# A change to a kernel

A Trainium2 kernel in raw Bass for eight cores. Each change is traced through the code before it is run; then its result is given, and at the end why.

## The reference

~~~python
import math
import jax, jax.numpy as jnp
from jax import lax
import numpy as np
D_MODEL = 1024
BATCH = 8
SEQ = 4096
DEPTH = 1
DEC_BATCH = 2
DEC_SEQ = 16384
PAST_LEN = 128
ATTN_WIDTH = D_MODEL // 2
CONV_WIDTH = D_MODEL - ATTN_WIDTH
HEAD_DIM = 64
N_ATTN_HEADS = ATTN_WIDTH // HEAD_DIM
ATTN_CONFIGS = ((128, 1), (512, 4), (2048, 16))
BLK = 64
CONV_K = 3
D_FF = ((int(math.ceil(8 * D_MODEL / 3)) + 255) // 256) * 256
IN_WIDTH = 3 * ATTN_WIDTH + 3 * CONV_WIDTH
ALPHA = (2.0 * DEPTH) ** 0.25
BETA = (8.0 * DEPTH) ** -0.25
LN_EPS = 1e-5
NEG = -1e30
kernel_name = "hymba_dilated_attn_shortconv_deepnorm_encoder"
def _alibi_slopes():
    return jnp.asarray(np.array([2.0 ** (-8.0 * (h + 1) / N_ATTN_HEADS) for h in range(N_ATTN_HEADS)], dtype=np.float32))
def _layernorm(x, g, b):
    xf = x.astype(jnp.float32)
    mu = jnp.mean(xf, axis=-1, keepdims=True)
    var = jnp.mean(jnp.square(xf - mu), axis=-1, keepdims=True)
    y = (xf - mu) * lax.rsqrt(var + LN_EPS) * g.astype(jnp.float32) + b.astype(jnp.float32)
    return y.astype(x.dtype)
def _rmsnorm(x, g):
    xf = x.astype(jnp.float32)
    y = xf * lax.rsqrt(jnp.mean(jnp.square(xf), axis=-1, keepdims=True) + LN_EPS) * g.astype(jnp.float32)
    return y.astype(x.dtype)
def _dilated_band_attention(q, k, v, window, dilation, slopes):
    B, S, H, Dh = q.shape
    d = dilation
    half = window // (2 * d)
    n = S // d
    nb = -(-n // BLK)
    n_pad = nb * BLK
    def to_sub(t):
        return t.reshape(B, n, d, H, Dh).transpose(0, 2, 1, 3, 4)
    qs = jnp.pad(to_sub(q), ((0, 0), (0, 0), (0, n_pad - n), (0, 0), (0, 0)))
    qs = qs.reshape(B, d, nb, BLK, H, Dh)
    pad_kv = ((0, 0), (0, 0), (BLK, n_pad - n + BLK), (0, 0), (0, 0))
    kp = jnp.pad(to_sub(k), pad_kv)
    vp = jnp.pad(to_sub(v), pad_kv)
    kb = jnp.concatenate([kp[:, :, o:o + n_pad].reshape(B, d, nb, BLK, H, Dh) for o in (0, BLK, 2 * BLK)], axis=3)
    vb = jnp.concatenate([vp[:, :, o:o + n_pad].reshape(B, d, nb, BLK, H, Dh) for o in (0, BLK, 2 * BLK)], axis=3)
    s = jnp.einsum('bdnqhc,bdnkhc->bdnhqk', qs, kb, preferred_element_type=jnp.float32) * (1.0 / math.sqrt(Dh))
    qi = jnp.arange(nb)[:, None] * BLK + jnp.arange(BLK)[None, :]
    kj = jnp.arange(nb)[:, None] * BLK - BLK + jnp.arange(3 * BLK)[None, :]
    rel = jnp.abs(qi[:, :, None] - kj[:, None, :])
    valid = ((kj >= 0) & (kj < n))[:, None, :] & (rel <= half)
    dist = (rel * d).astype(jnp.float32)
    bias = -slopes[None, :, None, None] * dist[:, None]
    s = jnp.where(valid[:, None], s + bias, NEG)
    m = jnp.max(s, axis=-1, keepdims=True)
    p = jnp.exp(s - m)
    den = jnp.sum(p, axis=-1, keepdims=True)
    lse = (m + jnp.log(den))[..., 0]
    o = jnp.einsum('bdnhqk,bdnkhc->bdnqhc', p / den, vb.astype(jnp.float32))
    o = o.reshape(B, d, n_pad, H, Dh)[:, :, :n].transpose(0, 2, 1, 3, 4).reshape(B, S, H, Dh)
    lse = lse.transpose(0, 1, 2, 4, 3).reshape(B, d, n_pad, H)[:, :, :n].transpose(0, 2, 1, 3).reshape(B, S, H)
    return o, lse
def _mixed_dilated_attention(q, k, v):
    slopes = _alibi_slopes()
    outs, lses = [], []
    for window, dilation in ATTN_CONFIGS:
        o, l = _dilated_band_attention(q, k, v, window, dilation, slopes)
        outs.append(o)
        lses.append(l)
    w = jax.nn.softmax(jnp.stack(lses, axis=-1), axis=-1)
    o = sum(outs[i] * w[..., i:i + 1] for i in range(len(ATTN_CONFIGS)))
    return o.astype(q.dtype)
def _short_conv(u, gate_b, gate_c, conv_w):
    h = gate_c * u
    hp = jnp.pad(h, ((0, 0), (1, 1), (0, 0)))
    c = conv_w[0] * hp[:, :-2] + conv_w[1] * hp[:, 1:-1] + conv_w[2] * hp[:, 2:]
    return gate_b * c
def _layer(x, w_in, conv_w, g_attn, g_conv, w_o, ln1_g, ln1_b, w_gate, w_up, w_down, ln2_g, ln2_b):
    B, S, _ = x.shape
    p = x @ w_in
    A = ATTN_WIDTH
    C = CONV_WIDTH
    q = p[..., 0:A].reshape(B, S, N_ATTN_HEADS, HEAD_DIM)
    k = p[..., A:2 * A].reshape(B, S, N_ATTN_HEADS, HEAD_DIM)
    v = p[..., 2 * A:3 * A].reshape(B, S, N_ATTN_HEADS, HEAD_DIM)
    u = p[..., 3 * A:3 * A + C]
    gate_b = p[..., 3 * A + C:3 * A + 2 * C]
    gate_c = p[..., 3 * A + 2 * C:3 * A + 3 * C]
    attn = _mixed_dilated_attention(q, k, v).reshape(B, S, A)
    conv = _short_conv(u, gate_b, gate_c, conv_w)
    mix = jnp.concatenate([_rmsnorm(attn, g_attn), _rmsnorm(conv, g_conv)], axis=-1) @ w_o
    x = _layernorm(ALPHA * x + mix, ln1_g, ln1_b)
    ffn = (jax.nn.silu(x @ w_gate) * (x @ w_up)) @ w_down
    x = _layernorm(ALPHA * x + ffn, ln2_g, ln2_b)
    return x
def setup_inputs(seed: int = 0) -> dict:
    key = jax.random.key(seed)
    ks = jax.random.split(key, 16)
    f32 = jnp.float32
    nrm = lambda k, s: jax.random.normal(k, s, dtype=f32)
    return {
        "x_prompt": nrm(ks[0], (BATCH, SEQ, D_MODEL)),
        "x_sample": nrm(ks[1], (DEC_BATCH, DEC_SEQ, D_MODEL)),
        "w_in": nrm(ks[2], (D_MODEL, IN_WIDTH)) * D_MODEL ** -0.5,
        "conv_w": nrm(ks[3], (CONV_K, CONV_WIDTH)) * CONV_K ** -0.5,
        "g_attn": 1.0 + 0.02 * nrm(ks[4], (ATTN_WIDTH,)),
        "g_conv": 1.0 + 0.02 * nrm(ks[5], (CONV_WIDTH,)),
        "w_o": nrm(ks[6], (D_MODEL, D_MODEL)) * (D_MODEL ** -0.5) * BETA,
        "ln1_g": 1.0 + 0.02 * nrm(ks[7], (D_MODEL,)),
        "ln1_b": 0.02 * nrm(ks[8], (D_MODEL,)),
        "w_gate": nrm(ks[9], (D_MODEL, D_FF)) * D_MODEL ** -0.5,
        "w_up": nrm(ks[10], (D_MODEL, D_FF)) * D_MODEL ** -0.5,
        "w_down": nrm(ks[11], (D_FF, D_MODEL)) * (D_FF ** -0.5) * BETA,
        "ln2_g": 1.0 + 0.02 * nrm(ks[12], (D_MODEL,)),
        "ln2_b": 0.02 * nrm(ks[13], (D_MODEL,)),
    }
def reference(x_prompt, x_sample, w_in, conv_w, g_attn, g_conv, w_o, ln1_g, ln1_b, w_gate, w_up, w_down, ln2_g, ln2_b):
    y_prompt = x_prompt
    y_sample = x_sample
    for _ in range(DEPTH):
        y_prompt = _layer(y_prompt, w_in, conv_w, g_attn, g_conv, w_o, ln1_g, ln1_b, w_gate, w_up, w_down, ln2_g, ln2_b)
        y_sample = _layer(y_sample, w_in, conv_w, g_attn, g_conv, w_o, ln1_g, ln1_b, w_gate, w_up, w_down, ln2_g, ln2_b)
    return (y_prompt, y_sample)
~~~

## The kernel

This version passes the check below. Parts that the changes do not touch are left out, as marked.

~~~python
import math
from contextlib import ExitStack
import numpy as np
import concourse.bass as bass
import concourse.mybir as mybir
from concourse.bass_utils import run_bass_kernel_spmd
F32 = mybir.dt.float32
BF16 = mybir.dt.bfloat16
ALU = mybir.AluOpType
AF = mybir.ActivationFunctionType
D = 1024
DFF = 2816
NF = DFF // 128
NOWN = 8192
WIN = 6144
HALO = 1024
ALPHA = 2.0 ** 0.25
LN_EPS = 1e-5
NEGB = -30000.0
NMB = 117
# ... lines 21 to 24 left out
        self.eng = eng
# ... lines 26 to 31 left out
class Prog:
    ENGS = ("tensor", "vector", "scalar", "gpsimd", "sync")
    def __init__(self, nc, es, dma_keys):
# ... lines 35 to 39 left out
        self.esem = {e: es.enter_context(nc.semaphore("pe_" + e)) for e in self.ENGS}
        self.dsem = {k: es.enter_context(nc.semaphore("dq_%d" % i)) for i, k in enumerate(dma_keys)}
# ... lines 42 to 47 left out
    def op(self, eng, fn, reads=(), writes=(), dma=None):
        o = _Op(eng, fn)
        deps = []
        for r in reads:
            w = self.last_w.get(r)
            if w is not None:
                deps.append(w)
        for wk in writes:
            w = self.last_w.get(wk)
            if w is not None:
                deps.append(w)
            deps.extend(self.readers.get(wk, ()))
        if self.barrier_deps[eng]:
            deps.extend(self.barrier_deps[eng])
            self.barrier_deps[eng] = []
        seen = set()
        for d in deps:
            if id(d) in seen:
                continue
            seen.add(id(d))
            if d.dma_key is None and d.eng == "tensor" and eng == "tensor" and dma is None:
                continue
            o.deps.append(d)
            d.signal = True
        if dma is not None:
            o.dma_key = dma
            self.dma_counts[dma] += 1
            o.dma_ord = self.dma_counts[dma]
            o.signal = True
            self.last_dma[dma] = o
        self.pending[eng].append(o)
        self.last_op[eng] = o
        for r in reads:
            self.readers.setdefault(r, []).append(o)
        for wk in writes:
            self.last_w[wk] = o
            self.readers[wk] = []
        self.nops += 1
        return o
    def flush(self, final=False):
# ... lines 88 to 102 left out
        def run(en, eng):
            waited = self.waited[en]
            for o in pend[en]:
                need = {}
                for d in o.deps:
                    if d.dma_key is not None:
                        key, val, sem = ("d", d.dma_key), 16 * d.dma_ord, dsem[d.dma_key]
                    else:
                        key, val, sem = ("e", d.eng), d.ordinal, esem[d.eng]
# ... lines 112 to 114 left out
                for key, (val, sem) in need.items():
# ... lines 116 to 118 left out
                    eng.wait_ge(sem, val)
# ... lines 120 to 122 left out
                elif o.signal:
                    inst.then_inc(esem[o.eng], 1)
            if final:
                for k, n in self.dma_counts.items():
                    if n and waited.get(("d", k), 0) < 16 * n and en in ("sync",):
                        eng.wait_ge(dsem[k], 16 * n)
# ... lines 129 to 148 left out
        for e in self.ENGS:
            self.barrier_deps[e] = list(bar)
def sl(start, n, step=1):
    return slice(start, start + (n - 1) * step + 1, step)
def build_nc(phases=("1a", "1b", "2"), dbg=False):
    SK = "ExternalOutput" if dbg else "Internal"
    nc = bass.Bass("TRN2", target_bir_lowering=False)
    dt = nc.dram_tensor
    xo = dt("xo", [NOWN, D], F32, kind="ExternalInput").ap()
    xh = dt("xh", [2 * HALO, D], F32, kind="ExternalInput").ap()
    mb_d = dt("mb", [128, 2 * NMB], F32, kind="ExternalInput").ap()
    etab_d = dt("etab", [128, 3 * 4 * 512], F32, kind="ExternalInput").ap()
    ident_d = dt("ident", [128, 128], F32, kind="ExternalInput").ap()
    w_in_d = dt("w_in", [D, 3 * D], F32, kind="ExternalInput").ap()
    w_o_d = dt("w_o", [D, D], F32, kind="ExternalInput").ap()
    w_gate_d = dt("w_gate", [D, DFF], F32, kind="ExternalInput").ap()
    w_up_d = dt("w_up", [D, DFF], F32, kind="ExternalInput").ap()
    w_down_d = dt("w_down", [DFF, D], F32, kind="ExternalInput").ap()
    cw_d = dt("cw", [128, 12], F32, kind="ExternalInput").ap()
    gcol_d = dt("gcol", [128, 8], F32, kind="ExternalInput").ap()
    lnp_d = dt("lnp", [128, 4 * D], F32, kind="ExternalInput").ap()
    lncol_d = dt("lncol", [128, 16], F32, kind="ExternalInput").ap()
    yo = dt("yo", [NOWN, D], F32, kind="ExternalOutput").ap()
    qs = dt("qs", [4, 128, NOWN], BF16, kind=SK).ap()
    ks = dt("ks", [4, 128, 2 * WIN], BF16, kind=SK).ap()
    vs = dt("vs", [4, 128, 2 * WIN], BF16, kind=SK).ap()
    ys = dt("ys", [4, 128, NOWN], BF16, kind=SK).ap()
# ... lines 176 to 186 stand in the diff
        identb = top.enter_context(nc.sbuf_tensor("identb", [128, 128], BF16))
        mbt = top.enter_context(nc.sbuf_tensor("mbt", [128, 2 * NMB], F32))
        cwt = top.enter_context(nc.sbuf_tensor("cwt", [128, 12], F32))
        gct = top.enter_context(nc.sbuf_tensor("gct", [128, 8], F32))
        lnc = top.enter_context(nc.sbuf_tensor("lnc", [128, 16], F32))
        def PS(b):
            return ("ps", b)
        P.op("sync", lambda e: e.dma_start(out=identf[:], in_=ident_d), writes=["identf"], dma="c_id")
        P.op("sync", lambda e: e.dma_start(out=mbt[:], in_=mb_d), writes=["mbt"], dma="c_mb")
        P.op("sync", lambda e: e.dma_start(out=cwt[:], in_=cw_d), writes=["cwt"], dma="c_cw")
        P.op("sync", lambda e: e.dma_start(out=gct[:], in_=gcol_d), writes=["gct"], dma="c_gc")
        P.op("sync", lambda e: e.dma_start(out=lnc[:], in_=lncol_d), writes=["lnc"], dma="c_lc")
        P.op("vector", lambda e: e.tensor_copy(out=identb[:], in_=identf[:]), reads=["identf"], writes=["identb"])
        with ExitStack() as s1:
          if "1a" in phases:
            sb = lambda name, shape, dtp: s1.enter_context(nc.sbuf_tensor("a_" + name, shape, dtp))
            ps = [s1.enter_context(nc.psum_tensor("psa%d" % i, [128, 512], F32)) for i in range(8)]
            win = sb("win", [128, 8, 3 * D], BF16)
            xt = [sb("xt%d" % i, [128, D], F32) for i in range(8)]
# ... lines 206 to 214 left out
            for cb in (1, 2, 0, 5, 3, 4):
                P.op("gpsimd", (lambda cb: lambda e: e.dma_start(out=win[:, :, cb * 512:(cb + 1) * 512], in_=w_in_d[:, cb * 512:(cb + 1) * 512].rearrange("(k p) n -> p k n", p=128)))(cb),
                     writes=[("win", cb), "win_ser"], dma="c_win")
            for f in range(NF if "nowgu" not in phases else 0):
                for g, wsrc in enumerate((w_gate_d, w_up_d)):
                    src = wsrc[:, f * 128:(f + 1) * 128].rearrange("(k p) n -> p k n", p=128)
                    dst = wgu[f, :, g * 1024:(g + 1) * 1024].rearrange("p (k n) -> p k n", k=8)
# ... lines 222 to 229 left out
            cnt = {"xt": 0, "st": 0, "tpb": 0, "pjb": 0, "gcs": 0, "yst": 0, "alt": 0}
# ... lines 231 to 236 left out
            def conv_finalize(c, n, slot_h, slot_g):
# ... lines 238 to 254 left out
                g0 = c * 4096 + (n - 2) * 512
# ... lines 256 to 272 left out
            def xload(ti):
                if ti >= len(all_tiles):
                    return
                c_, n_ = all_tiles[ti]
                src_, r0_ = tile_src(c_, n_)
                for tt in range(4):
                    xs = (ti * 4 + tt) % 8
# ... lines 280 to 284 left out
            for c in range(2 if "notiles" not in phases else 0):
# ... lines 286 to 293 left out
                for n in tiles:
                    own = 2 <= n <= 9
                    if own:
                        src, r0 = xo, c * 4096 + (n - 2) * 512
                    elif n < 2:
                        src, r0 = xh, n * 512
                    else:
                        src, r0 = xh, HALO + (n - 10) * 512
# ... lines 302 to 304 left out
                    for tt in range(4):
                        xs = (ti * 4 + tt) % 8
# ... lines 307 to 324 left out
                    for kind, j in groups:
# ... lines 326 to 334 left out
                        if kind == "q":
                            dst = qs[j, :, c * 4096 + (n - 2) * 512: c * 4096 + (n - 1) * 512]
                        elif kind == "k":
                            dst = ks[j, :, c * WIN + n * 512: c * WIN + (n + 1) * 512]
                        else:
                            dst = vs[j, :, c * WIN + n * 512: c * WIN + (n + 1) * 512]
                        P.op("sync", (lambda dst, ss: lambda e: e.dma_start(out=dst, in_=st[ss][:]))(dst, ss),
                             reads=[("st", ss)], dma="st%d" % ss)
                    if need_uc:
                        for j in range(4):
# ... lines 345 to 354 left out
                            bu = 2 + cnt["pjb"] % 6
                            cnt["pjb"] += 1
                            col0 = 1536 + j * 128
                            for k in range(8):
                                P.op("tensor", (lambda b, k, col0, xTs: lambda e: e.matmul(ps[b][:, :], lhsT=win[:, k, col0:col0 + 128], rhs=xT[xTs][:, k, :], start=(k == 0), stop=(k == 7)))(bu, k, col0, xTs),
                                     reads=[("win", col0 // 512)] + [("xT", xTs, t_, k // 4) for t_ in range(4)], writes=[PS(bu)])
                            P.op("vector", (lambda hs, j, b, gsl: lambda e: e.tensor_tensor(out=hb[hs][:, j, 1:513], in0=ps[b][:, :], in1=gcs[gsl][:], op=ALU.mult))(hs, j, bu, gsl),
                                 reads=[("gcs", gsl)], writes=[PS(bu), ("hb", hs, j)])
                            if own:
                                bg = 2 + cnt["pjb"] % 6
                                cnt["pjb"] += 1
                                col0 = 2048 + j * 128
                                for k in range(8):
                                    P.op("tensor", (lambda b, k, col0, xTs: lambda e: e.matmul(ps[b][:, :], lhsT=win[:, k, col0:col0 + 128], rhs=xT[xTs][:, k, :], start=(k == 0), stop=(k == 7)))(bg, k, col0, xTs),
                                         reads=[("win", col0 // 512)] + [("xT", xTs, t_, k // 4) for t_ in range(4)], writes=[PS(bg)])
                                P.op("scalar", (lambda gs, j, b: lambda e: e.activation(out=gbb[gs][:, j, :], in_=ps[b][:, :], func=AF.Copy))(gs, j, bg),
                                     writes=[PS(bg), ("gbb", gs, j)])
                        hkeys = [("hb", hs, j) for j in range(4)]
                        if prev_h is not None and prev_h[0] == n - 1:
# ... lines 374 to 376 left out
                            P.op("vector", (lambda hs, ph: lambda e: e.tensor_copy(out=hb[ph][:, :, 513:514], in_=hb[hs][:, :, 1:2]))(hs, ph),
                                 reads=hkeys, writes=[("hbg", ph)])
                            if 2 <= n - 1 <= 9:
                                conv_finalize(c, n - 1, ph, (n - 1) % 2)
                        else:
                            P.op("vector", (lambda hs: lambda e: e.memset(hb[hs][:, :, 0:1], 0.0))(hs), writes=[("hbg", hs)])
                        prev_h = (n, hs)
                        if c == 0 and n == 9:
# ... lines 385 to 390 stand in the diff
            ps = [None] * 8
            for i in (0, 1, 4, 5, 6, 7):
                ps[i] = s2.enter_context(nc.psum_tensor("psb%d" % i, [128, 512], F32))
            psb16 = {i: s2.enter_context(nc.psum_tensor("psh%d" % i, [128, 1024], BF16)) for i in (2, 3)}
            et = sb("et", [128, 3 * 4, 2, 256], BF16)
            Qp = [sb("Qp%d" % i, [128, 2, 4096], BF16) for i in range(2)]
            Kp = [sb("Kp%d" % i, [128, WIN], BF16) for i in range(2)]
# ... lines 398 to 403 left out
            P.op("gpsimd", lambda e: e.dma_start(out=et[:].rearrange("p a h n -> p (a h n)"), in_=etab_d), writes=["et"], dma="c_et")
# ... lines 405 to 409 left out
            bsmall = "bsmall" in phases
# ... lines 411 to 478 left out
            def back(u, U):
                vsl, psl = u % 8, u % 8
                c0, N, jj, ntile, d, Q, q0, di = U["c0"], U["N"], U["jj"], U["ntile"], U["d"], U["Q"], U["q0"], U["di"]
                for h2, pacc in ((0, U["pa"]), (1, U["pb"])):
                    P.op("tensor", (lambda pacc, h2, vsl, psl, c0, N, jj, ntile: lambda e: e.matmul(
                        ps[pacc][:, c0:c0 + N], lhsT=Va[vsl][:, h2 * 128:(h2 + 1) * 128], rhs=PT[psl][:, h2, 0:N],
                        start=(jj == 0), stop=(jj == ntile - 1), skip_group_check=True))(pacc, h2, vsl, psl, c0, N, jj, ntile),
                        reads=[("Va", vsl), ("VaO", vsl), ("PT", psl)], writes=[PS(pacc)])
                if U["last_of_blk"]:
                    for h2, pacc in ((0, U["pa"]), (1, U["pb"])):
                        if di == 0:
                            P.op("vector", (lambda h2, pacc, q0, Q, d: lambda e: e.tensor_copy(out=acc[h2][:, sl(q0, Q, d)], in_=ps[pacc][:, 0:Q]))(h2, pacc, q0, Q, d),
                                 writes=[PS(pacc), ("acc", h2)])
                        else:
                            P.op("vector", (lambda h2, pacc, q0, Q, d: lambda e: e.tensor_tensor(out=acc[h2][:, sl(q0, Q, d)], in0=ps[pacc][:, 0:Q], in1=acc[h2][:, sl(q0, Q, d)], op=ALU.add))(h2, pacc, q0, Q, d),
                                 writes=[PS(pacc), ("acc", h2)])
                if U["last_of_hp"]:
                    c, hp = U["c"], U["hp"]
                    asl = U["lp"]
                    for cc in range(4):
                        csl = slice(cc * 1024, (cc + 1) * 1024)
                        P.op("scalar", (lambda csl: lambda e: e.activation(out=rec[0:64, :], in_=acc[0][64:128, csl], func=AF.Ln))(csl), reads=[("acc", 0)], writes=["recA"])
                        P.op("scalar", lambda e: e.activation(out=rec[0:64, :], in_=rec[0:64, :], func=AF.Exp, scale=-1.0), writes=["recA"])
                        P.op("vector", (lambda asl, csl: lambda e: e.tensor_tensor(out=At[asl][0:64, csl], in0=acc[0][0:64, csl], in1=rec[0:64, :], op=ALU.mult))(asl, csl),
                             reads=[("acc", 0), "recA"], writes=[("At", asl)])
                        P.op("scalar", (lambda csl: lambda e: e.activation(out=rec[64:128, :], in_=acc[1][0:64, csl], func=AF.Ln))(csl), reads=[("acc", 1)], writes=["recB"])
                        P.op("scalar", lambda e: e.activation(out=rec[64:128, :], in_=rec[64:128, :], func=AF.Exp, scale=-1.0), writes=["recB"])
                        P.op("vector", (lambda asl, csl: lambda e: e.tensor_tensor(out=At[asl][64:128, csl], in0=acc[1][64:128, csl], in1=rec[64:128, :], op=ALU.mult))(asl, csl),
                             reads=[("acc", 1), "recB"], writes=[("At", asl)])
                    P.op("sync", (lambda asl, hp, c: lambda e: e.dma_start(out=ats[hp, :, c * 4096:(c + 1) * 4096], in_=At[asl][:]))(asl, hp, c),
                         reads=[("At", asl)], dma="at%d" % asl)
            SKEW = 4
            for i in range(len(units) + SKEW):
                if i < len(units):
                    front(i, units[i])
# ... lines 514 to 557 stand in the diff
            def tick():
                for it_ in deferred:
                    it_[0] -= 1
                due = [it_ for it_ in deferred if it_[0] <= 0]
# ... lines 562 to 729 stand in the diff
        P.flush(final=True)
    return nc
def _etab():
    slopes = np.array([2.0 ** (-8.0 * (h + 1) / 8) for h in range(8)], dtype=np.float64)
    a = np.arange(128)[:, None]
    b = np.arange(256)[None, :]
    band = ((b - a) >= 0) & ((b - a) <= 128)
# ... lines 737 to 743 left out
def _maskbias(valid):
    mb = np.zeros((128, 2 * NMB), dtype=np.float32)
    a = np.arange(128)
    for c in range(2):
        col = c * NMB
        for d, (k00, ntile) in zip(CFG, ((960, 33), (192, 9), (0, 3))):
            for r in range(d):
                for j in range(ntile):
                    w = (k00 + 128 * j + a) * d + r
                    mb[:, col] = np.where(valid[c][w], 0.0, NEGB)
                    col += 1
        assert col == (c + 1) * NMB
    return mb
_NC_CACHE = {}
def kernel(x_prompt, x_sample, w_in, conv_w, g_attn, g_conv, w_o, ln1_g, ln1_b, w_gate, w_up, w_down, ln2_g, ln2_b):
# ... lines 759 to 763 left out
    cw = f32(np.asarray(conv_w).reshape(3, 4, 128).transpose(2, 1, 0).reshape(128, 12))
    gcol = f32(np.concatenate([np.asarray(g_attn), np.asarray(g_conv)]).reshape(8, 128).T)
    lnp = f32(np.broadcast_to(np.stack([np.asarray(ln1_g), np.asarray(ln1_b), np.asarray(ln2_g), np.asarray(ln2_b)]).reshape(1, 4 * D), (128, 4 * D)))
# ... lines 767 to 770 left out
    for c in range(8):
        s, qd = c // 4, c % 4
        own0 = 4096 * qd
        xo = np.concatenate([x_prompt[c], x_sample[s, own0:own0 + 4096]], axis=0)
# ... lines 775 to 792 left out
    for c in range(8):
        yo = np.asarray(res.results[c]["yo"], dtype=np.float32)
# ... lines 795 to 798 left out
~~~

## The check

Each version is built for the chip and then run in the instruction-level simulator with its race detector on. The run must end, and the outputs must be finite and agree with the reference within bounds. A version can fail by a data race, a semaphore race, a deadlock, NaN or inf, wrong values, a read of memory that it has not written, or a refusal by the build. The simulator fills memory that was never written with NaN and refuses most reads of bytes that still belong to an earlier tile.

## Change 1, to the kernel above

~~~diff
--- before.py
+++ after.py
@@ -176,11 +176,11 @@
     ats = dt("ats", [4, 128, NOWN], BF16, kind=SK).ap()
     wgu = dt("wgu", [NF, 128, 2 * 8 * 128], BF16, kind=SK).ap()
     dma_keys = (["xt%d" % i for i in range(8)] + ["st%d" % i for i in range(12)] + ["yst0", "yst1", "zero"]
-                + ["c_%s" % n for n in ("mb", "et", "id", "cw", "gc", "ln", "win", "wo", "wo2", "wd", "lc")]
+                + ["c_%s" % n for n in ("mb", "et", "id", "cw", "gc", "ln", "win", "wo", "wo2", "lc")]
                 + ["wgu_c%d" % i for i in range(4)]
                 + ["ld_q0", "ld_q1", "ld_k0", "ld_k1", "ld_v0", "ld_v1", "at0", "at1"]
-                + ["a2_0", "a2_1", "y2_0", "y2_1", "x2_0", "x2_1", "x2_2", "x2_3", "wr0", "wr1", "wr2", "wr3",
-                   "o2_0", "o2_1"])
+                + ["a2_0", "y2_0", "x2_0", "x2_1", "x2_2", "wr0", "wr1", "wr2", "wr3",
+                   "o2_0", "o2_1"] + ["c_wd%d" % i for i in range(NF // 2)])
     with ExitStack() as top:
         P = Prog(nc, top, dma_keys)
         identf = top.enter_context(nc.sbuf_tensor("identf", [128, 128], F32))
@@ -385,6 +385,15 @@
                             P.op("vector", (lambda hs: lambda e: e.memset(hb[hs][:, :, 513:514], 0.0))(hs), writes=[("hbg", hs)])
                             conv_finalize(c, 9, hs, 9 % 2)
             P.flush()
+        wo = top.enter_context(nc.sbuf_tensor("c_wo", [128, 8, D], BF16))
+        wr = [top.enter_context(nc.sbuf_tensor("c_wr%d" % i, [128, 2, 8, 128], BF16)) for i in range(4)]
+        sw = ExitStack()
+        wos = [sw.enter_context(nc.sbuf_tensor("c_wos%d" % i, [128, D], F32)) for i in range(2)]
+        for j in range(8):
+            P.op("sync", (lambda j: lambda e: e.dma_start(out=wos[j % 2][:], in_=w_o_d[j * 128:(j + 1) * 128, :]))(j), writes=[("wos", j % 2)], dma="c_wo" if j % 2 == 0 else "c_wo2")
+            P.op("vector", (lambda j: lambda e: e.tensor_scalar(out=wo[:, j, :], in0=wos[j % 2][:], scalar1=gct[:, j:j + 1], scalar2=None, op0=ALU.mult))(j), reads=[("wos", j % 2), "gct"], writes=[("wo", j)])
+        for i in range(4):
+            P.op("sync", (lambda i: lambda e: e.dma_start(out=wr[i][:].rearrange("p g k n -> p (g k n)"), in_=wgu[i, :, :]))(i), writes=[("wr", i)], dma="wr%d" % i)
         with ExitStack() as s2:
           if "1b" in phases:
             sb = lambda name, shape, dtp: s2.enter_context(nc.sbuf_tensor("b_" + name, shape, dtp))
@@ -514,44 +523,46 @@
                 if i - SKEW >= 0:
                     back(i - SKEW, units[i - SKEW])
             P.flush()
+        sw.close()
         with ExitStack() as s3:
-          if "2" in phases:
             sb = lambda name, shape, dtp: s3.enter_context(nc.sbuf_tensor("c_" + name, shape, dtp))
-            ps = [s3.enter_context(nc.psum_tensor("psc%d" % i, [128, 512], F32)) for i in range(8)]
+            NPAIR = 4
+            pp = [s3.enter_context(nc.psum_tensor("psc%d" % i, [128, 2, 512], F32)) for i in range(NPAIR)]
             wd = sb("wd", [128, NF, D], BF16)
-            wo = sb("wo", [128, 8, D], BF16)
             lnp = sb("lnp", [128, 4, D], F32)
-            wr = [sb("wr%d" % i, [128, 2, 8, 128], BF16) for i in range(4)]
-            A2 = [sb("A2_%d" % i, [128, 4, 512], BF16) for i in range(2)]
-            Y2 = [sb("Y2_%d" % i, [128, 4, 512], BF16) for i in range(2)]
-            sq = sb("sq", [128, 8, 512], BF16)
+            A2 = sb("A2", [128, 4, 512], BF16)
+            Y2 = sb("Y2", [128, 4, 512], BF16)
+            sqA = sb("sqA", [128, 4, 512], BF16)
+            sqB = sb("sqB", [128, 4, 512], BF16)
             ones = sb("ones", [128, 2], BF16)
+            mhalf = sb("mhalf", [128, 8], F32)
             x2 = [sb("x2_%d" % i, [128, D], F32) for i in range(3)]
-            x1 = sb("x1", [128, 6, D], F32)
+            NX1 = 7
+            x1 = [sb("x1_%d" % i, [128, D], F32) for i in range(NX1)]
+            x1b = [sb("x1b%d" % i, [128, D], BF16) for i in range(2)]
             zb = sb("zb", [128, D], F32)
             zb2 = sb("zb2", [128, D], F32)
-            wof = zb2
             x1T = sb("x1T", [128, 8, 512], BF16)
             hT = sb("hT", [128, NF, 512], BF16)
             sg = [sb("sg%d" % i, [128, 512], F32) for i in range(2)]
             ob = [sb("ob%d" % i, [128, D], F32) for i in range(2)]
-            rs = sb("rs", [128, 8], F32)
+            rs = [sb("rs%d" % i, [128, 8], F32) for i in range(2)]
             stats = [sb("stats%d" % i, [128, 2, 6], F32) for i in range(2)]
             mv = [sb("mv%d" % i, [128, 2], F32) for i in range(2)]
-            sc = [sb("sc%d" % i, [128, 4], F32) for i in range(2)]
+            sc = [sb("sc%d" % i, [128, 2], F32) for i in range(2)]
+            EPS1 = LN_EPS / (ALPHA * ALPHA)
+            NB = NOWN // 512
+            cnt = {"pair": 0, "x2": 0, "ob": 0}
+            def next_pair():
+                i = cnt["pair"] % NPAIR
+                cnt["pair"] += 1
+                return i
+            def mm(out, lhsT, rhs, start, stop, reads, writes):
+                P.op("tensor", lambda e: e.matmul(out, lhsT=lhsT, rhs=rhs, start=start, stop=stop), reads=reads, writes=writes)
+            def load(dst, src, writes, dma, eng="sync"):
+                P.op(eng, lambda e: e.dma_start(out=dst, in_=src), writes=writes, dma=dma)
             P.op("vector", lambda e: e.memset(ones[:], 1.0), writes=["ones"])
-            def phase2_setup_rest():
-                for j in range(8):
-                    stg, skeys = (zb, [("zb", 0), ("zb", 1)]) if j % 2 == 0 else (zb2, [("zb2", 0), ("zb2", 1)])
-                    P.op("sync", (lambda j, stg: lambda e: e.dma_start(out=stg[:], in_=w_o_d[j * 128:(j + 1) * 128, :]))(j, stg), writes=skeys, dma="c_wo" if j % 2 == 0 else "c_wo2")
-                    P.op("vector", (lambda j, stg: lambda e: e.tensor_scalar(out=wo[:, j, :], in0=stg[:], scalar1=gct[:, j:j + 1], scalar2=None, op0=ALU.mult))(j, stg),
-                         reads=skeys + ["gct"], writes=[("wo", j)])
-                P.op("sync", lambda e: e.dma_start(out=lnp[:].rearrange("p a n -> p (a n)"), in_=lnp_d), writes=["lnp"], dma="c_ln")
-                for f0 in range(0, NF, 2):
-                    P.op("gpsimd", (lambda f0: lambda e: e.dma_start(out=wd[:, f0:f0 + 2, :], in_=w_down_d[f0 * 128:(f0 + 2) * 128, :].rearrange("(f p) n -> p f n", p=128)))(f0),
-                         writes=["wd"], dma="c_wd")
-            cnt = {"x2": 0, "wr": 0, "gb": 0, "db": 0, "ob": 0, "alt": 0}
-            EPS1 = LN_EPS / (ALPHA * ALPHA)
+            P.op("vector", lambda e: e.memset(mhalf[:], -0.5), writes=["mhalf"])
             deferred = []
             def defer(n, fn):
                 deferred.append([n, fn])
@@ -562,168 +573,151 @@
                 for it_ in due:
                     deferred.remove(it_)
                     it_[1]()
-            def layernorm(src, dst, gi, eps, src_keys, dst_key, gb_eng, si, apply_gb=True, pre=None, post=None, delay=0):
+            def ln_stats(src, src_keys, eps, si):
                 st_, mv_, sc_ = stats[si], mv[si], sc[si]
                 kk = lambda n: (n, si)
-                def stage_a():
-                    if pre is not None:
-                        pre()
-                    for hh in range(2):
-                        P.op("vector", (lambda hh: lambda e: e.bn_stats(out=st_[:, hh, :], in_=src[:, hh * 512:(hh + 1) * 512]))(hh),
-                             reads=src_keys, writes=[kk("stats%d" % hh)])
-                    P.op("vector", lambda e: e.bn_aggr(out=mv_[:], in_=st_[:].rearrange("p a s -> p (a s)")), reads=[kk("stats0"), kk("stats1")], writes=[kk("mv")])
-                    P.op("vector", lambda e: e.tensor_scalar(out=sc_[:, 0:1], in0=mv_[:, 1:2], scalar1=eps, scalar2=None, op0=ALU.add), reads=[kk("mv")], writes=[kk("sc0")])
-                def stage_b():
-                    P.op("scalar", lambda e: e.activation(out=sc_[:, 1:2], in_=sc_[:, 0:1], func=AF.Sqrt), reads=[kk("sc0")], writes=[kk("sc1")])
-                def stage_c():
-                    P.op("vector", lambda e: e.reciprocal(out=sc_[:, 2:3], in_=sc_[:, 1:2]), reads=[kk("sc1")], writes=[kk("sc2")])
-                    P.op("vector", lambda e: e.scalar_tensor_tensor(out=sc_[:, 3:4], in0=mv_[:, 0:1], scalar=-1.0, in1=sc_[:, 2:3], op0=ALU.mult, op1=ALU.mult), reads=[kk("mv"), kk("sc2")], writes=[kk("sc3")])
-                    P.op("vector", lambda e: e.tensor_scalar(out=dst, in0=src, scalar1=sc_[:, 2:3], scalar2=sc_[:, 3:4], op0=ALU.mult, op1=ALU.add), reads=[kk("sc2"), kk("sc3")] + list(src_keys), writes=[dst_key])
-                    if apply_gb:
-                        P.op(gb_eng, lambda e: e.tensor_tensor(out=dst, in0=dst, in1=lnp[:, gi, :], op=ALU.mult), reads=["lnp"], writes=[dst_key])
-                        P.op(gb_eng, lambda e: e.tensor_tensor(out=dst, in0=dst, in1=lnp[:, gi + 1, :], op=ALU.add), reads=["lnp"], writes=[dst_key])
-                    if post is not None:
-                        post()
-                if delay < 0:
-                    stage_a(); stage_b(); stage_c()
-                else:
-                    if delay == 0:
-                        stage_a()
-                    else:
-                        defer(delay, stage_a)
-                    defer(delay + 1, stage_b)
-                    defer(delay + 2, stage_c)
-            NB = NOWN // 512 if "p2small" not in phases else 2
+                for hh in range(2):
+                    P.op("vector", (lambda hh: lambda e: e.bn_stats(out=st_[:, hh, :], in_=src[:, hh * 512:(hh + 1) * 512]))(hh), reads=src_keys, writes=[kk("stats%d" % hh)])
+                P.op("vector", lambda e: e.bn_aggr(out=mv_[:], in_=st_[:].rearrange("p a s -> p (a s)")), reads=[kk("stats0"), kk("stats1")], writes=[kk("mv")])
+                P.op("vector", lambda e: e.tensor_scalar(out=sc_[:, 0:1], in0=mv_[:, 1:2], scalar1=eps, scalar2=None, op0=ALU.add), reads=[kk("mv")], writes=[kk("sc0")])
+                P.op("gpsimd", lambda e: e.tensor_tensor(out=sc_[:, 1:2], in0=sc_[:, 0:1], in1=mhalf[:, 0:1], op=ALU.pow), reads=[kk("sc0"), "mhalf"], writes=[kk("sc1")])
+            def ln_apply(dst, dst_key, src, src_keys, gi, si):
+                mv_, sc_ = mv[si], sc[si]
+                kk = lambda n: (n, si)
+                P.op("vector", lambda e: e.tensor_scalar(out=dst, in0=src, scalar1=mv_[:, 0:1], scalar2=sc_[:, 1:2], op0=ALU.subtract, op1=ALU.mult), reads=[kk("mv"), kk("sc1")] + src_keys, writes=[dst_key])
+                P.op("gpsimd", lambda e: e.tensor_tensor(out=dst, in0=dst, in1=lnp[:, gi, :], op=ALU.mult), reads=["lnp"], writes=[dst_key])
+                P.op("gpsimd", lambda e: e.tensor_tensor(out=dst, in0=dst, in1=lnp[:, gi + 1, :], op=ALU.add), reads=["lnp"], writes=[dst_key])
+            def front_load(tb):
+                g0 = tb * 512
+                for j in range(4):
+                    load(A2[:, j, :], ats[j, :, g0:g0 + 512], ["A2"], "a2_0")
+                    load(Y2[:, j, :], ys[j, :, g0:g0 + 512], ["Y2"], "y2_0")
+            def x2_load(tb, tt):
+                g, xs = tb * 512 + tt * 128, (tb * 4 + tt) % 3
+                load(x2[xs][:], xo[g:g + 128, :], [("x2", xs)], "x2_%d" % xs)
+            def front_sq(tb):
+                P.op("scalar", lambda e: e.activation(out=sqA[:], in_=A2[:], func=AF.Square), reads=["A2"], writes=["sqA"])
+                P.op("gpsimd", lambda e: e.tensor_tensor(out=sqB[:], in0=Y2[:], in1=Y2[:], op=ALU.mult), reads=["Y2"], writes=["sqB"])
+            def front_ssq(tb):
+                pi, ri = next_pair(), tb % 2
+                for tt in range(4):
+                    for ab, s_, k_ in ((0, sqA, "sqA"), (1, sqB, "sqB")):
+                        for j in range(4):
+                            mm(pp[pi][:, 0, tt * 2 + ab:tt * 2 + ab + 1], s_[:, j, tt * 128:(tt + 1) * 128], ones[:, 0:1], j == 0, j == 3, [k_, "ones"], [PS((pi, 0))])
+                P.op("vector", lambda e: e.tensor_scalar(out=rs[ri][:], in0=pp[pi][:, 0, 0:8], scalar1=ALPHA * ALPHA / 512.0, scalar2=LN_EPS * ALPHA * ALPHA, op0=ALU.mult, op1=ALU.add), writes=[PS((pi, 0)), ("rs", ri)])
+                P.op("gpsimd", lambda e: e.tensor_tensor(out=rs[ri][:], in0=rs[ri][:], in1=mhalf[:], op=ALU.pow), reads=["mhalf"], writes=[("rs", ri)])
+            def front_mix(tb, tt):
+                xs, xsl, ri = (tb * 4 + tt) % 3, (tb * 4 + tt) % NX1, tb % 2
+                for half in range(2):
+                    pi = next_pair()
+                    hsl = slice(half * 512, (half + 1) * 512)
+                    for ab, s_, k_ in ((0, A2, "A2"), (1, Y2, "Y2")):
+                        for j in range(4):
+                            mm(pp[pi][:, ab, :], s_[:, j, tt * 128:(tt + 1) * 128], wo[:, ab * 4 + j, hsl], j == 0, j == 3, [k_, ("wo", ab * 4 + j)], [PS((pi, ab))])
+                    P.op("vector", (lambda pi, hsl: lambda e: e.scalar_tensor_tensor(out=zb[:, hsl], in0=pp[pi][:, 0, :], scalar=rs[ri][:, 2 * tt:2 * tt + 1], in1=x2[xs][:, hsl], op0=ALU.mult, op1=ALU.add))(pi, hsl), reads=[("rs", ri), ("x2", xs)], writes=[PS((pi, 0)), ("zb", half)])
+                    P.op("vector", (lambda pi, hsl: lambda e: e.scalar_tensor_tensor(out=zb[:, hsl], in0=pp[pi][:, 1, :], scalar=rs[ri][:, 2 * tt + 1:2 * tt + 2], in1=zb[:, hsl], op0=ALU.mult, op1=ALU.add))(pi, hsl), reads=[("rs", ri)], writes=[PS((pi, 1)), ("zb", half)])
+                zk = [("zb", 0), ("zb", 1)]
+                ln_stats(zb, zk, EPS1, 0)
+                def apply():
+                    ln_apply(x1[xsl][:], ("x1", xsl), zb[:], zk, 0, 0)
+                def cast():
+                    xb = (tb * 4 + tt) % 2
+                    P.op("scalar", lambda e: e.activation(out=x1b[xb][:], in_=x1[xsl][:], func=AF.Copy), reads=[("x1", xsl)], writes=[("x1b", xb)])
+                return apply, cast
+            def front_tr(tb, tt):
+                xb, pi = (tb * 4 + tt) % 2, next_pair()
+                pv = pp[pi][:, 0, :].bitcast(BF16)
+                for k in range(8):
+                    P.op("tensor", (lambda k: lambda e: e.transpose(out=pv[:, k * 128:(k + 1) * 128], in_=x1b[xb][:, k * 128:(k + 1) * 128], identity=identb[:]))(k), reads=[("x1b", xb), "identb"], writes=[PS((pi, 0))])
+                P.op("scalar", lambda e: e.activation(out=x1T[:, :, tt * 128:(tt + 1) * 128], in_=pv.rearrange("p (k t) -> p k t", k=8), func=AF.Copy), writes=[PS((pi, 0)), ("x1T", tt)])
             x1T_keys = [("x1T", tt) for tt in range(4)]
-            def front_start(tb):
-                g0, bs = tb * 512, tb % 2
-                for j in range(4):
-                    P.op("sync", (lambda j, bs, g0: lambda e: e.dma_start(out=A2[bs][:, j, :], in_=ats[j, :, g0:g0 + 512]))(j, bs, g0), writes=[("A2", bs)], dma="a2_%d" % bs)
-                    P.op("sync", (lambda j, bs, g0: lambda e: e.dma_start(out=Y2[bs][:, j, :], in_=ys[j, :, g0:g0 + 512]))(j, bs, g0), writes=[("Y2", bs)], dma="y2_%d" % bs)
-                x2_load(tb, 0)
-                x2_load(tb, 1)
-            def front_sq(tb):
-                bs = tb % 2
-                P.op("scalar", (lambda bs: lambda e: e.activation(out=sq[:, 0:4, :], in_=A2[bs][:], func=AF.Square))(bs), reads=[("A2", bs)], writes=["sqA"])
-                P.op("gpsimd", (lambda bs: lambda e: e.tensor_tensor(out=sq[:, 4:8, :], in0=Y2[bs][:], in1=Y2[bs][:], op=ALU.mult))(bs), reads=[("Y2", bs)], writes=["sqB"])
-            def front_ssq(tb):
-                for tt in range(4):
-                    for ab in range(2):
-                        for j in range(4):
-                            P.op("tensor", (lambda tt, ab, j: lambda e: e.matmul(ps[3][:, tt * 2 + ab:tt * 2 + ab + 1], lhsT=sq[:, ab * 4 + j, tt * 128:(tt + 1) * 128], rhs=ones[:, 0:1], start=(j == 0), stop=(j == 3)))(tt, ab, j),
-                                 reads=["sqA" if ab == 0 else "sqB", "ones"], writes=[PS(3)])
-                P.op("vector", lambda e: e.tensor_scalar(out=rs[:], in0=ps[3][:, 0:8], scalar1=ALPHA * ALPHA / 512.0, scalar2=LN_EPS * ALPHA * ALPHA, op0=ALU.mult, op1=ALU.add), writes=[PS(3), "rs"])
-                P.op("scalar", lambda e: e.activation(out=rs[:], in_=rs[:], func=AF.Sqrt), writes=["rs"])
-                P.op("vector", lambda e: e.reciprocal(out=rs[:], in_=rs[:]), writes=["rs"])
-            def x2_load(tb, tt):
-                xs = (tb * 4 + tt) % 3
-                g = tb * 512 + tt * 128
-                P.op("sync", (lambda xs, g: lambda e: e.dma_start(out=x2[xs][:], in_=xo[g:g + 128, :]))(xs, g), writes=[("x2", xs)], dma="x2_%d" % xs)
-            def front_mix(tb, tt, immediate=False):
-                g0, bs = tb * 512, tb % 2
-                xs = (tb * 4 + tt) % 3
-                for ab, src2 in ((0, A2[bs]), (1, Y2[bs])):
-                    for half in range(2):
-                        b = ab * 2 + half
-                        for j in range(4):
-                            P.op("tensor", (lambda b, src2, j, tt, ab, half: lambda e: e.matmul(ps[b][:, :], lhsT=src2[:, j, tt * 128:(tt + 1) * 128], rhs=wo[:, ab * 4 + j, half * 512:(half + 1) * 512], start=(j == 0), stop=(j == 3)))(b, src2, j, tt, ab, half),
-                                 reads=[("A2", bs) if ab == 0 else ("Y2", bs), ("wo", ab * 4 + j)], writes=[PS(b)])
-                def stt():
-                    for half in range(2):
-                        hsl = slice(half * 512, (half + 1) * 512)
-                        P.op("vector", (lambda half, hsl, xs, tt: lambda e: e.scalar_tensor_tensor(out=zb[:, hsl], in0=ps[half][:, :], scalar=rs[:, 2 * tt:2 * tt + 1], in1=x2[xs][:, hsl], op0=ALU.mult, op1=ALU.add))(half, hsl, xs, tt),
-                             reads=["rs", ("x2", xs)], writes=[PS(half), ("zb", half)])
-                        P.op("vector", (lambda half, hsl, tt: lambda e: e.scalar_tensor_tensor(out=zb[:, hsl], in0=ps[2 + half][:, :], scalar=rs[:, 2 * tt + 1:2 * tt + 2], in1=zb[:, hsl], op0=ALU.mult, op1=ALU.add))(half, hsl, tt),
-                             reads=["rs"], writes=[PS(2 + half), ("zb", half)])
-                    if tt + 2 < 4:
-                        x2_load(tb, tt + 2)
-                xsl = (tb * 4 + tt) % 6
-                layernorm(zb[:], x1[:, xsl, :], 0, EPS1, [("zb", 0), ("zb", 1)], ("x1", xsl), "gpsimd", 0, apply_gb=False, pre=stt, delay=(-1 if immediate else 1))
-            def front_tr(tb, tt):
-                xsl = (tb * 4 + tt) % 6
-                for kg in range(2):
-                    b = 6 + kg
-                    for kk in range(4):
-                        k = kg * 4 + kk
-                        P.op("tensor", (lambda b, kk, k, xsl: lambda e: e.transpose(out=ps[b][:, kk * 128:(kk + 1) * 128], in_=x1[:, xsl, k * 128:(k + 1) * 128], identity=identf[:]))(b, kk, k, xsl),
-                             reads=[("x1", xsl), "identf"], writes=[PS(b)])
-                    for kk in range(4):
-                        k = kg * 4 + kk
-                        cnt["alt"] += 1
-                        if cnt["alt"] % 2:
-                            P.op("scalar", (lambda b, kk, k, tt: lambda e: e.activation(out=x1T[:, k, tt * 128:(tt + 1) * 128], in_=ps[b][:, kk * 128:(kk + 1) * 128], func=AF.Identity, bias=lnc[:, 8 + k:9 + k], scale=lnc[:, k:k + 1]))(b, kk, k, tt),
-                                 reads=["lnc"], writes=[PS(b), ("x1T", tt)])
-                        else:
-                            P.op("vector", (lambda b, kk, k, tt: lambda e: e.tensor_scalar(out=x1T[:, k, tt * 128:(tt + 1) * 128], in0=ps[b][:, kk * 128:(kk + 1) * 128], scalar1=lnc[:, k:k + 1], scalar2=lnc[:, 8 + k:9 + k], op0=ALU.mult, op1=ALU.add))(b, kk, k, tt),
-                                 reads=["lnc"], writes=[PS(b), ("x1T", tt)])
-                P.op("gpsimd", (lambda xsl: lambda e: e.tensor_tensor(out=x1[:, xsl, :], in0=x1[:, xsl, :], in1=lnp[:, 0, :], op=ALU.mult))(xsl), reads=["lnp"], writes=[("x1", xsl)])
-                P.op("gpsimd", (lambda xsl: lambda e: e.tensor_tensor(out=x1[:, xsl, :], in0=x1[:, xsl, :], in1=lnp[:, 1, :], op=ALU.add))(xsl), reads=["lnp"], writes=[("x1", xsl)])
             def wload(gidx):
-                if gidx >= NB * NF:
-                    return
-                ws, f = gidx % 4, gidx % NF
-                P.op("sync", (lambda ws, f: lambda e: e.dma_start(out=wr[ws][:].rearrange("p g k n -> p (g k n)"), in_=wgu[f, :, :]))(ws, f), writes=[("wr", ws)], dma="wr%d" % ws)
-            def gateup(tb, hooks=()):
-                for f in range(NF):
-                    for hf, hfn in hooks:
-                        if hf == f:
-                            hfn()
-                    gidx = tb * NF + f
-                    ws = gidx % 4
-                    gbk = 4 + 2 * (gidx % 2)
-                    for g in range(2):
-                        for k in range(8):
-                            P.op("tensor", (lambda gbk, g, k, ws: lambda e: e.matmul(ps[gbk + g][:, :], lhsT=wr[ws][:, g, k, :], rhs=x1T[:, k, :], start=(k == 0), stop=(k == 7)))(gbk, g, k, ws),
-                                 reads=[("wr", ws)] + x1T_keys, writes=[PS(gbk + g)])
-                    wload(gidx + 4)
-                    sgs = f % 2
-                    P.op("scalar", (lambda sgs, gbk: lambda e: e.activation(out=sg[sgs][:], in_=ps[gbk][:, :], func=AF.Silu))(sgs, gbk), writes=[PS(gbk), ("sg", sgs)])
-                    P.op("vector", (lambda sgs, gbk, f: lambda e: e.tensor_tensor(out=hT[:, f, :], in0=ps[gbk + 1][:, :], in1=sg[sgs][:], op=ALU.mult))(sgs, gbk, f),
-                         reads=[("sg", sgs)], writes=[PS(gbk + 1), ("hT", f)])
-                    tick()
+                if gidx < NB * NF:
+                    ws, f = gidx % 4, gidx % NF
+                    load(wr[ws][:].rearrange("p g k n -> p (g k n)"), wgu[f, :, :], [("wr", ws)], "wr%d" % ws)
+            def gateup(tb, f):
+                gidx = tb * NF + f
+                ws, pi, sgs = gidx % 4, next_pair(), f % 2
+                for g in range(2):
+                    for k in range(8):
+                        mm(pp[pi][:, g, :], wr[ws][:, g, k, :], x1T[:, k, :], k == 0, k == 7, [("wr", ws)] + x1T_keys, [PS((pi, g))])
+                wload(gidx + 4)
+                P.op("scalar", lambda e: e.activation(out=sg[sgs][:], in_=pp[pi][:, 0, :], func=AF.Silu), writes=[PS((pi, 0)), ("sg", sgs)])
+                P.op("vector", lambda e: e.tensor_tensor(out=hT[:, f, :], in0=pp[pi][:, 1, :], in1=sg[sgs][:], op=ALU.mult), reads=[("sg", sgs)], writes=[PS((pi, 1)), ("hT", f)])
             def down(tb, tt):
-                g0 = tb * 512
+                pi, xsl = next_pair(), (tb * 4 + tt) % NX1
+                g, os_ = tb * 512 + tt * 128, cnt["ob"] % 2
+                cnt["ob"] += 1
+                zk = [("zb2", 0), ("zb2", 1)]
                 for half in range(2):
-                    b = 4 + half
-                    xsl = (tb * 4 + tt) % 6
                     hsl = slice(half * 512, (half + 1) * 512)
                     for f in range(NF):
-                        P.op("tensor", (lambda b, f, tt, half: lambda e: e.matmul(ps[b][:, :], lhsT=hT[:, f, tt * 128:(tt + 1) * 128], rhs=wd[:, f, half * 512:(half + 1) * 512], start=(f == 0), stop=(f == NF - 1)))(b, f, tt, half),
-                             reads=[("hT", f), "wd"], writes=[PS(b)])
-                        if f == 10 or f == NF - 1:
+                        mm(pp[pi][:, half, :], hT[:, f, tt * 128:(tt + 1) * 128], wd[:, f, hsl], f == 0, f == NF - 1, [("hT", f), ("wd", f // 2)], [PS((pi, half))])
+                        if f == 10:
                             tick()
-                    P.op("vector", (lambda b, hsl, xsl: lambda e: e.scalar_tensor_tensor(out=zb2[:, hsl], in0=x1[:, xsl, hsl], scalar=ALPHA, in1=ps[b][:, :], op0=ALU.mult, op1=ALU.add))(b, hsl, xsl),
-                         reads=[("x1", xsl)], writes=[PS(b), ("zb2", half)])
-            def down_ln(tb, tt):
-                g = tb * 512 + tt * 128
-                os_ = cnt["ob"] % 2
-                cnt["ob"] += 1
+                    P.op("vector", (lambda half, hsl: lambda e: e.scalar_tensor_tensor(out=zb2[:, hsl], in0=x1[xsl][:, hsl], scalar=ALPHA, in1=pp[pi][:, half, :], op0=ALU.mult, op1=ALU.add))(half, hsl), reads=[("x1", xsl)], writes=[PS((pi, half)), ("zb2", half)])
+                    if half == 0:
+                        tick()
+                ln_stats(zb2, zk, LN_EPS, 1)
                 def store():
-                    P.op("sync", (lambda os_, g: lambda e: e.dma_start(out=yo[g:g + 128, :], in_=ob[os_][:]))(os_, g), reads=[("ob", os_)], dma="o2_%d" % os_)
-                layernorm(zb2[:], ob[os_][:], 2, LN_EPS, [("zb2", 0), ("zb2", 1)], ("ob", os_), "gpsimd", 1, post=store, delay=0)
-            front_start(0)
-            for g in range(4):
-                wload(g)
-            phase2_setup_rest()
+                    P.op("sync", lambda e: e.dma_start(out=yo[g:g + 128, :], in_=ob[os_][:]), reads=[("ob", os_)], dma="o2_%d" % os_)
+                defer(2, lambda: ln_apply(ob[os_][:], ("ob", os_), zb2[:], zk, 2, 1))
+                defer(5, store)
+                tick()
+            def mix_deferred(tb, tt):
+                apply, cast = front_mix(tb, tt)
+                defer(2, apply)
+                defer(5, cast)
+            load(lnp[:].rearrange("p a n -> p (a n)"), lnp_d, ["lnp"], "c_ln")
+            front_load(0)
+            x2_load(0, 0)
+            x2_load(0, 1)
+            x2_load(0, 2)
+            for f0 in range(0, NF, 2):
+                load(wd[:, f0:f0 + 2, :], w_down_d[f0 * 128:(f0 + 2) * 128, :].rearrange("(f p) n -> p f n", p=128), [("wd", f0 // 2)], "c_wd%d" % (f0 // 2), eng="gpsimd")
             front_sq(0)
             front_ssq(0)
             for tt in range(4):
-                front_mix(0, tt, immediate=True)
-                front_tr(0, tt)
+                apply, cast = front_mix(0, tt)
+                apply()
+                cast()
+                if tt == 0:
+                    x2_load(0, 3)
+                if tt > 0:
+                    front_tr(0, tt - 1)
+            front_tr(0, 3)
             for tb in range(NB):
                 nxt = tb + 1 < NB
-                if nxt:
-                    gateup(tb, hooks=((1, (lambda tb: lambda: front_start(tb + 1))(tb)), (6, (lambda tb: lambda: front_sq(tb + 1))(tb)), (9, (lambda tb: lambda: front_ssq(tb + 1))(tb)),
-                                      (13, (lambda tb: lambda: front_mix(tb + 1, 0))(tb)), (18, (lambda tb: lambda: front_mix(tb + 1, 1))(tb))))
-                else:
-                    gateup(tb)
+                for f in range(NF):
+                    if nxt:
+                        if f == 1:
+                            front_load(tb + 1)
+                            x2_load(tb + 1, 0)
+                            x2_load(tb + 1, 1)
+                            x2_load(tb + 1, 2)
+                        if f == 4:
+                            front_sq(tb + 1)
+                        if f == 6:
+                            front_ssq(tb + 1)
+                        if f in (9, 13):
+                            mix_deferred(tb + 1, (f - 9) // 4)
+                        if f == 13:
+                            x2_load(tb + 1, 3)
+                        if f == 17:
+                            mix_deferred(tb + 1, 2)
+                    gateup(tb, f)
+                    tick()
                 for tt in range(4):
                     down(tb, tt)
                     if nxt:
-                        if tt < 2:
-                            front_mix(tb + 1, tt + 2)
-                        front_tr(tb + 1, tt)
-                    down_ln(tb, tt)
+                        if tt == 0:
+                            front_tr(tb + 1, 0)
+                            front_tr(tb + 1, 1)
+                            mix_deferred(tb + 1, 3)
+                        if tt == 1:
+                            front_tr(tb + 1, 2)
+                        if tt == 3:
+                            front_tr(tb + 1, 3)
             while deferred:
                 tick()
             P.flush()
~~~

### Trace

1. Hunks in order.
 - Keys: `c_wd`, `a2_1`, `y2_1` and `x2_3` go; `c_wd0` to `c_wd10` come.
 - Between phase 1a and 1b: `wo` and `wr` move to `top`; `wos` (two F32 stages) lives in `sw`; `wo` is filled, and four `wr` slots are loaded from `wgu`.
 - `sw.close()` comes after phase 1b, and the `if "2"` guard goes.
 - Phase 2 buffers: PSUM becomes four two-bank pairs; `A2` and `Y2` become single; `sqA`, `sqB`, `mhalf`, seven `x1` tiles and two bf16 `x1b` tiles appear.
 - Layer norm: split into `ln_stats` and `ln_apply`, with a GpSimd power of -0.5.
 - Front: `front_mix` returns `apply` and `cast`; `front_tr` transposes `x1b` in bf16.
 - Main loop: new places for hooks and ticks.

2. Keys. Used in phase 2: `a2_0`, `y2_0`, `x2_0` to `x2_2` (index `% 3`), `wr0` to `wr3`, `o2_0`, `o2_1`, `c_ln`, and `"c_wd%d" % (f0 // 2)` for 0 to 10. NF // 2 is 11, so each name exists. `c_wo` and `c_wo2` stay.

3. Phase 2 space, bytes per partition: `wd` 45056, `lnp` 16384, `A2`+`Y2` 8192, `sqA`+`sqB` 8192, `x2` 12288, `x1` 28672, `x1b` 4096, `zb`+`zb2` 8192, `x1T` 8192, `hT` 22528, `sg` 4096, `ob` 8192. These sum to 174080. Small tiles: `ones` 4, `mhalf` 32, `rs` 64, `stats` 96, `mv` 16, `sc` 16, so 228. On `top`: `wo` 16384, `wr` 16384, and constants 512+256+936+48+32+64 = 1848. The total is 208924. The Trainium skill's SBUF page gives about 208 KiB usable, so about 4,000 remain. The old layout sums to 208876, only 48 less, and it was built. Phase 1b grows by 40960; its other tiles are left out, so that total cannot be formed.

4. PSUM. Four tensors of 2 x 512 F32 fill 16 KiB, eight banks. Each matmul targets `pp[pi][:, g, :]`, one bank. `front_tr` views one bank as 1024 bf16, with 8 x 128 columns at unit step. Source and output are both bf16, so the transpose dtype matches. Do the `front_ssq` groups harm each other? Each column's four matmuls finish before the next group's start, and a start clears bits, not data, by the PSUM page. No group is left open.

5. Early `wo` load. DMA j=0 writes `wos[0]`, vector reads it, DMA j=2 lists `("wos", 0)` in `writes` and so waits on that reader through `deps.extend(self.readers.get(wk, ()))`. The last, j=7, uses `wos[1]` the same way. The early `wr` load reads `wgu`, written in 1a. `P.flush()` precedes, and `self.barrier_deps[e] = list(bar)` makes the first sync operation wait. How `bar` is filled is left out. `sw.close()` follows a flush as well.

6. GpSimd power. `sc_[:, 0:1]` and `mhalf[:, 0:1]` are SBUF F32; `mhalf` is written by vector and listed in reads. `rs` is first moved from PSUM by vector, so GpSimd touches no PSUM. Whether the builder takes a power there the Trainium skill does not say. Same-engine dependencies are recorded, since only tensor-to-tensor is skipped.

7. Single `A2`/`Y2`. `front_load(tb + 1)` at f=1 follows `front_mix(tb, 3)`, issued in the previous block's down phase; the readers are recorded, so the write waits. The four loads share a key, and each depends on the previous by write-after-write, so no two are in flight on one semaphore.

8. `x2`. For block 1: slots 1, 2, 0 at f=1; tile 3 goes to slot 7 % 3 = 1 at f=13. Tile 0 read slot 1 inside `front_mix` at f=9, not deferred. The load is later and waits for it.

9. `x1` with seven slots. At tb=0, block 1's tiles 0 to 2 take slots 4, 5, 6 while slots 0 to 3 are live. Tile 3 takes 7 % 7 = 0, issued after `down(0, 0)` has read slot 0. The reader is recorded.

10. `zb` and the slot-0 statistics under deferral. `mix_deferred` at f=9 sets apply to 2 and cast to 5. Ticks come once after each `gateup`: f=9 leaves 1, f=10 leaves 0, so apply is issued at f=10. The next `front_mix` is at f=13 and its apply at f=14; f=17 gives apply at f=18. No `zb` is overwritten before its apply.

11. `x1b` under the same count. Could a cast overwrite a tile that its transpose has not read? The slot is `xb = (tb * 4 + tt) % 2`, which equals tt % 2. Block 1, with tb=0 in the loop:
 - tile 0: registered at f=9, ticks at f=9, 10, 11, 12, 13, cast issued at f=13 into `x1b[0]`;
 - tile 1: registered at f=13, cast issued at f=17 into `x1b[1]`;
 - tile 2: registered at f=17, ticks at f=17, 18, 19, 20, 21, cast issued at f=21 into `x1b[0]`.
 
 NF is 22, so f=21 is the last trip and its `tick()` runs. `front_tr(tb + 1, 0)` is issued only afterwards, under `if tt == 0:` in the down loop, after `down(tb, 0)`. No `front_tr` for block 1 stands before it.

12. So at tile 2's cast, `("x1b", 0)` has a last writer (tile 0's cast) and no reader. The cast is ordered after the earlier write and replaces it. `front_tr(1, 0)` then depends on the newest writer, tile 2, and transposes its 128 rows into `x1T[:, :, 0:128]`. `front_tr(1, 1)` reads `x1b[1]`, still tile 1. `front_tr(1, 2)` reads `x1b[0]`, tile 2, correctly.

13. Is it repaired later? Tile 3's cast goes to `x1b[1]`; nothing rewrites tile 0. `gateup(1, f)` uses `x1T` with columns 0 to 127 equal to columns 256 to 383. `down(1, 0)` then adds `ALPHA` times the right `x1` tile to another tile's feed-forward result. The same occurs for blocks 2 to 15; block 0 escapes, because its start-up loop calls `front_tr(0, tt - 1)` one tile behind the cast. Hence 15 x 128 of 8192 rows per core are wrong by a full-size term, but finite.

14. Would it be seen as a race instead? Every access to `x1b[0]` is ordered by recorded dependencies; the order is simply wrong, and all bytes read were written.

15. `zb2` in the down phase: apply registered with 2 is issued at the next down's f=10 tick, before the next write of `zb2`. The store at 5 follows it, and `ob` alternates. `wr` slots reload after their matmuls are recorded.

16. Weighing. The lost tile in `x1b[0]` is certain on every schedule and gives finite, ordered, wrong rows. The lesser doubts are a builder refusal of the GpSimd power or the bf16 view, and the phase 1b space that cannot be summed. The forecast is wrong values.

Verdict before the run: it gives wrong values (chance of passing: 4 in 100).

### Result

The version gave wrong values.

~~~text
output 0 (8, 4096, 1024): relative error 1.885e-01 (under 2e-2 is asked for); farthest at (4, 3178, 910): 2.2005257606506348 for -0.0004944801330566406
output 1 (2, 16384, 1024): relative error 2.017e-01 (under 2e-2 is asked for); farthest at (1, 3079, 583): 2.1912777423858643 for -0.065511055290699
~~~

## Trying a fix

Steps 11 to 13 found it: tile 2's cast replaces tile 0 in `x1b[0]` before `front_tr(tb + 1, 0)`. Rows 3178 and 3079 are rows 106 and 7 of their blocks, so tile 0. The repair must issue that cast between `front_tr(tb + 1, 0)` and `front_tr(tb + 1, 2)`.

~~~diff
--- before.py
+++ after.py
@@ -705,5 +705,6 @@
                             x2_load(tb + 1, 3)
                         if f == 17:
-                            mix_deferred(tb + 1, 2)
+                            apply2, cast2 = front_mix(tb + 1, 2)
+                            defer(2, apply2)
                     gateup(tb, f)
                     tick()
@@ -713,4 +714,5 @@
                         if tt == 0:
                             front_tr(tb + 1, 0)
+                            cast2()
                             front_tr(tb + 1, 1)
                             mix_deferred(tb + 1, 3)
~~~

Tile 2's apply still comes at f=18, before its cast, and the cast now waits for tile 0's recorded transposes. `front_tr(tb + 1, 2)` follows after `down(tb, 1)`. Tile 3's cast already comes after `front_tr(tb + 1, 1)`. No buffer grows. The errors' ratio, 0.935, matches the root of 7/8, as 7 of 8 prompt blocks and all 8 sample blocks per core are hit, so a second fault is unlikely. Chance of passing: 95 in 100.

The patched version passed the check.

The run confirms that the moved cast keeps tile 0 for its transpose. The patched version was not run on a chip.

The patch cures the fault. It gives up tile 2's deferred cast at f=21, which now waits behind `down(tb, 0)` and tile 0's transposes. "must issue that cast between" holds for two slots only: a third `x1b` slot, with `% 3` in `cast` and `front_tr`, would also do, for 2048 bytes per partition.

## Why change 1 failed

`op` orders a write after the recorded last writer and readers of its key, but it cannot keep data for a reader that has not yet been issued. The casts issued before the first transpose may therefore not outnumber the slots.

Before the change there was no `x1b`: `front_tr` transposed `x1` itself, from six slots.

By the code, a chip would be harmed too, since the wrong data is the program's own order (not run on a chip).

The trace in hindsight. The forecast was right; steps 11 to 13 decided it, and their trips and the 15 x 128 rows recount correctly.

Step 7 is false for tb = 0: "issued in the previous block's down phase", whereas `front_mix(0, 3)` is issued in the start-up loop. The ordering still holds.

Step 15 is false for tt = 3: "issued at the next down's f=10 tick", whereas after `down(tb, 3)` the next tick is that of f = 0 in the next block, or the final `while deferred`. `zb2` stays safe.

Step 5 rested on the left-out filling of `bar`, and step 3 left the phase 1b total open. The patched version passed with the GpSimd power, the bf16 view and the phase 1b space unchanged, so build and simulator accept them.

To carry over. When casts into a rotating buffer are deferred and their readers moved later, list write and read issue points for one middle block and check at every write, not only before the first read, that all readers of the slot's previous contents have already been issued. Tracked dependencies order an overwrite without preserving its data for a later reader.
